# Reordering of the mixer's squared-output and gating stages, with renumbered semaphore waits, an earlier partial-product copy in the FFN, and a split final-norm sum

A Trainium2 kernel in raw Bass, reviewed for correctness before it was run.

## The reference

~~~python
import jax, jax.numpy as jnp
from jax import lax
import numpy as np
D_MODEL = 1024
BATCH = 1
SEQ = 512
DEPTH = 2
DEC_BATCH = 8
DEC_SEQ = 4
PAST_LEN = 4096
PAGE_SIZE = 128
N_MIXERS = 2
N_GLA = (DEPTH + 1) // 2
N_HGRN = DEPTH // 2
CHUNK = 64
GLA_HEADS = 4
GLA_KEY_DIM = D_MODEL // 2
GLA_VAL_DIM = D_MODEL
GLA_DK = GLA_KEY_DIM // GLA_HEADS
GLA_DV = GLA_VAL_DIM // GLA_HEADS
GLA_GATE_RANK = 16
GLA_GATE_NORM = 16.0
HGRN_EXPAND = 128
HGRN_HEADS = D_MODEL // HGRN_EXPAND
HGRN_F_DIM = D_MODEL
HGRN_I_DIM = D_MODEL
HGRN_DF = HGRN_F_DIM // HGRN_HEADS
HGRN_DI = HGRN_I_DIM // HGRN_HEADS
D_FF = 2816
PLE_DIM = 256
RMS_EPS = 1e-6
kernel_name = 'hybrid_gla_hgrn2_macaron_step'
def rms_norm(x, w):
    xf = x.astype(jnp.float32)
    y = xf * lax.rsqrt(jnp.mean(xf * xf, axis=-1, keepdims=True) + RMS_EPS)
    return (y * w.astype(jnp.float32)).astype(x.dtype)
def swiglu(h, w_gu, w_down):
    gate, up = jnp.split(h @ w_gu, 2, axis=-1)
    return (jax.nn.silu(gate) * up) @ w_down
def chunked_gated_linear_recurrence(q, k, v, g, s0, scale):
    B, T, H, K = q.shape
    V = v.shape[-1]
    c = min(CHUNK, T)
    n = -(-T // c)
    pad = n * c - T
    f32 = jnp.float32
    q, k, v, g = (a.astype(f32) for a in (q, k, v, g))
    if pad:
        pw = ((0, 0), (0, pad), (0, 0), (0, 0))
        q, k, v, g = (jnp.pad(a, pw) for a in (q, k, v, g))
    to_chunks = lambda a: jnp.moveaxis(a.reshape(B, n, c, H, a.shape[-1]), 1, 0)
    mask = jnp.tril(jnp.ones((c, c), dtype=bool))[None, :, :, None, None]
    def step(S, inp):
        qc, kc, vc, gc = inp
        b = jnp.cumsum(gc, axis=1)
        rel = b[:, :, None] - b[:, None, :]
        decay = jnp.exp(jnp.where(mask, rel, -jnp.inf))
        attn = jnp.einsum('bthk,bshk,btshk->bhts', qc, kc, decay) * scale
        o_intra = jnp.einsum('bhts,bshv->bthv', attn, vc)
        o_inter = jnp.einsum('bthk,bhkv->bthv', qc * jnp.exp(b), S) * scale
        b_last = b[:, -1]
        k_dec = kc * jnp.exp(b_last[:, None] - b)
        S_new = S * jnp.exp(b_last)[..., None] + jnp.einsum('bshk,bshv->bhkv', k_dec, vc)
        return S_new, o_intra + o_inter
    S, o = lax.scan(step, s0.astype(f32), (to_chunks(q), to_chunks(k), to_chunks(v), to_chunks(g)))
    o = jnp.moveaxis(o, 0, 1).reshape(B, n * c, H, V)[:, :T]
    return o, S.astype(s0.dtype)
def gla_mixer(u, w_in, w_gk_up, b_gk, gn, w_out, s0):
    B, T, _ = u.shape
    z = u @ w_in
    cuts = np.cumsum([GLA_KEY_DIM, GLA_KEY_DIM, GLA_VAL_DIM, GLA_VAL_DIM]).tolist()
    q, k, v, g, r = jnp.split(z, cuts, axis=-1)
    gk = jax.nn.log_sigmoid((r @ w_gk_up + b_gk).astype(jnp.float32)) / GLA_GATE_NORM
    heads = lambda a, d: a.reshape(B, T, GLA_HEADS, d)
    o, s = chunked_gated_linear_recurrence(heads(q, GLA_DK), heads(k, GLA_DK), heads(v, GLA_DV),
                                           heads(gk, GLA_DK), s0, GLA_DK ** -0.5)
    o = rms_norm(o.astype(u.dtype), gn) * jax.nn.silu(heads(g, GLA_DV))
    return o.reshape(B, T, GLA_VAL_DIM) @ w_out, s
def hgrn2_mixer(u, w_in, gn, w_out, lb, s0):
    B, T, _ = u.shape
    z = u @ w_in
    cuts = [HGRN_F_DIM, 2 * HGRN_F_DIM, 2 * HGRN_F_DIM + HGRN_I_DIM]
    q, f, i, g = jnp.split(z, cuts, axis=-1)
    q = jax.nn.silu(q)
    f = f.astype(jnp.float32)
    log_f = jnp.logaddexp(jnp.log(lb), jnp.log1p(-lb) + jax.nn.log_sigmoid(f))
    k = (1.0 - lb) * jax.nn.sigmoid(-f)
    heads = lambda a, d: a.reshape(B, T, HGRN_HEADS, d)
    o, s = chunked_gated_linear_recurrence(heads(q, HGRN_DF), heads(k, HGRN_DF), heads(i, HGRN_DI),
                                           heads(log_f, HGRN_DF), s0, 1.0)
    o = rms_norm(o.astype(u.dtype), gn) * jax.nn.silu(heads(g, HGRN_DI))
    return o.reshape(B, T, HGRN_I_DIM) @ w_out, s
def trunk(x, p, st_gla, st_hgrn, ffn1_norm, ffn1_w_gu, ffn1_w_down, mix_norm,
          gla_w_in, gla_w_gk_up, gla_b_gk, gla_gn, gla_w_out,
          hgrn_w_in, hgrn_gn, hgrn_w_out, hgrn_lower_bounds,
          ffn2_norm, ffn2_w_gu, ffn2_w_down, ple_norm, ple_w_gate, ple_w_proj, final_norm):
    lbs = jax.nn.softmax(hgrn_lower_bounds.astype(jnp.float32), axis=0)
    lbs = jnp.cumsum(lbs, axis=0) - lbs[0]
    new_gla, new_hgrn = [], []
    h = x
    for li in range(DEPTH):
        h = h + 0.5 * swiglu(rms_norm(h, ffn1_norm[li]), ffn1_w_gu[li], ffn1_w_down[li])
        u = rms_norm(h, mix_norm[li])
        j = li // N_MIXERS
        if li % N_MIXERS == 0:
            m, s = gla_mixer(u, gla_w_in[j], gla_w_gk_up[j], gla_b_gk[j], gla_gn[j], gla_w_out[j], st_gla[j])
            new_gla.append(s)
        else:
            m, s = hgrn2_mixer(u, hgrn_w_in[j], hgrn_gn[j], hgrn_w_out[j], lbs[li], st_hgrn[j])
            new_hgrn.append(s)
        h = h + m
        h = h + 0.5 * swiglu(rms_norm(h, ffn2_norm[li]), ffn2_w_gu[li], ffn2_w_down[li])
        gate = jax.nn.sigmoid(rms_norm(h, ple_norm[li]) @ ple_w_gate[li])
        h = h + gate * (p[li] @ ple_w_proj[li])
    return rms_norm(h, final_norm), jnp.stack(new_gla), jnp.stack(new_hgrn)
def setup_inputs(seed: int = 0) -> dict:
    key = jax.random.key(seed)
    ks = iter(jax.random.split(key, 40))
    nrm = lambda shape, scale: jax.random.normal(next(ks), shape, jnp.float32) * scale
    gain = lambda shape: 1.0 + nrm(shape, 0.02)
    D = D_MODEL
    gla_in_w = 2 * GLA_KEY_DIM + 2 * GLA_VAL_DIM + GLA_GATE_RANK
    hgrn_in_w = 2 * HGRN_F_DIM + 2 * HGRN_I_DIM
    return {
        'x_prompt': nrm((BATCH, SEQ, D), 1.0),
        'x_sample': nrm((DEC_BATCH, DEC_SEQ, D), 1.0),
        'state_gla': nrm((N_GLA, DEC_BATCH, GLA_HEADS, GLA_DK, GLA_DV), 0.5),
        'state_hgrn': nrm((N_HGRN, DEC_BATCH, HGRN_HEADS, HGRN_DF, HGRN_DI), 0.5),
        'p_prompt': nrm((DEPTH, BATCH, SEQ, PLE_DIM), 1.0),
        'p_sample': nrm((DEPTH, DEC_BATCH, DEC_SEQ, PLE_DIM), 1.0),
        'ffn1_norm': gain((DEPTH, D)),
        'ffn1_w_gu': nrm((DEPTH, D, 2 * D_FF), D ** -0.5),
        'ffn1_w_down': nrm((DEPTH, D_FF, D), D_FF ** -0.5),
        'mix_norm': gain((DEPTH, D)),
        'gla_w_in': nrm((N_GLA, D, gla_in_w), D ** -0.5),
        'gla_w_gk_up': nrm((N_GLA, GLA_GATE_RANK, GLA_KEY_DIM), GLA_GATE_RANK ** -0.5),
        'gla_b_gk': nrm((N_GLA, GLA_KEY_DIM), 0.1),
        'gla_gn': gain((N_GLA, GLA_DV)),
        'gla_w_out': nrm((N_GLA, GLA_VAL_DIM, D), GLA_VAL_DIM ** -0.5),
        'hgrn_w_in': nrm((N_HGRN, D, hgrn_in_w), D ** -0.5),
        'hgrn_gn': gain((N_HGRN, HGRN_DI)),
        'hgrn_w_out': nrm((N_HGRN, HGRN_I_DIM, D), HGRN_I_DIM ** -0.5),
        'hgrn_lower_bounds': nrm((DEPTH, HGRN_F_DIM), 0.1),
        'ffn2_norm': gain((DEPTH, D)),
        'ffn2_w_gu': nrm((DEPTH, D, 2 * D_FF), D ** -0.5),
        'ffn2_w_down': nrm((DEPTH, D_FF, D), D_FF ** -0.5),
        'ple_norm': gain((DEPTH, D)),
        'ple_w_gate': nrm((DEPTH, D, D), D ** -0.5),
        'ple_w_proj': nrm((DEPTH, PLE_DIM, D), PLE_DIM ** -0.5),
        'final_norm': gain((D,)),
    }
def reference(x_prompt, x_sample, state_gla, state_hgrn, p_prompt, p_sample,
              ffn1_norm, ffn1_w_gu, ffn1_w_down, mix_norm,
              gla_w_in, gla_w_gk_up, gla_b_gk, gla_gn, gla_w_out,
              hgrn_w_in, hgrn_gn, hgrn_w_out, hgrn_lower_bounds,
              ffn2_norm, ffn2_w_gu, ffn2_w_down, ple_norm, ple_w_gate, ple_w_proj, final_norm):
    weights = (ffn1_norm, ffn1_w_gu, ffn1_w_down, mix_norm,
               gla_w_in, gla_w_gk_up, gla_b_gk, gla_gn, gla_w_out,
               hgrn_w_in, hgrn_gn, hgrn_w_out, hgrn_lower_bounds,
               ffn2_norm, ffn2_w_gu, ffn2_w_down, ple_norm, ple_w_gate, ple_w_proj, final_norm)
    bp = x_prompt.shape[0]
    zero_gla = jnp.zeros((N_GLA, bp, GLA_HEADS, GLA_DK, GLA_DV), jnp.float32)
    zero_hgrn = jnp.zeros((N_HGRN, bp, HGRN_HEADS, HGRN_DF, HGRN_DI), jnp.float32)
    y_prompt, gla_prompt, hgrn_prompt = trunk(x_prompt, p_prompt, zero_gla, zero_hgrn, *weights)
    y_sample, gla_sample, hgrn_sample = trunk(x_sample, p_sample, state_gla, state_hgrn, *weights)
    return (y_prompt, y_sample, gla_prompt, gla_sample, hgrn_prompt, hgrn_sample)
_drawn_inputs = setup_inputs
def setup_inputs(seed=0):
    import zlib
    import numpy as np
    out = dict(_drawn_inputs(seed))
    spreads = {}
    factors = {'ffn1_norm': 3.729,
     'gla_gn': 15.034,
     'hgrn_gn': 57.296,
     'ffn2_norm': 6.566,
     'ple_norm': 64.0,
     'final_norm': 7.773}
    for name, (base, spread) in spreads.items():
        noise = np.random.default_rng([zlib.crc32(name.encode()), seed]).standard_normal(out[name].shape)
        drawn = base * np.exp(spread * noise) if base else spread * noise
        out[name] = __import__('jax').numpy.asarray(drawn.astype(out[name].dtype))
    for name, factor in factors.items():
        out[name] = (out[name] * factor).astype(out[name].dtype)
    return out
~~~

## The kernel before

This version passed the check below.

Parts that the change does not touch are left out, as marked.

~~~python
from contextlib import ExitStack
import concourse.bass as bass
from concourse import mybir
ALU = mybir.AluOpType
ACT = mybir.ActivationFunctionType
F32 = mybir.dt.float32
F32R = mybir.dt.float32r
U32 = mybir.dt.uint32
P = 128
D = 1024
KT_D = D // P
T_PROMPT = 512
N_SEQ, T_SEQ = 8, 4
T_SAMPLE = N_SEQ * T_SEQ
T = T_PROMPT + T_SAMPLE
HALF = T // 2
F_FF = 2816
NF = F_FF // P
PLE = 256
EPS = 1e-6
RING = 4
UNIT = 1024
ROW_GN = 9 * KT_D
ROW_BGK = ROW_GN + 3
ROW_LB = ROW_BGK + 4
VROWS = ROW_LB + 2 * KT_D
N_VEC_LOADS = 9
N_LN = 12
DOWN_KT = [(0, 8), (8, 16), (16, 22)]
PLAIN = 2
NK = NF - PLAIN
KH = KT_D // 2
UP_UNITS = 2 * PLAIN
DOWN_UNITS = 3 * KT_D
FFN_UNITS = UP_UNITS + DOWN_UNITS
CHUNK = 128
NCH = T_PROMPT // CHUNK
LEVELS = 7
REP = P // T_SAMPLE
LASTTILE = T - P
SROW = P - T_SAMPLE
VCOLS = 512
GLA_UNITS = [13, 12]
HGRN_UNITS = [16, 16]
OUT_UNITS = 8
PLE_GATE_UNITS, PLE_PROJ_UNITS = 8, 2
PLE_ORDER = [0, 1, None, None, 2, 3, 4, 5, 6, 7]
START = {}
# ... lines 49 to 61 left out
N_UNITS = _n
# ... lines 63 to 94 left out
GROUPS = [Group(gi) for gi in range(4)]
N_STATE = [0]
# ... lines 97 to 99 left out
N_HEADS = [0, 2, 4, 8, 12]
N_KD = [0, 1, 2, 4, 6]
SEQ_PARTS = [(0, 1, 2), (3, 4, 5), (6, 7)]
US_BANKS = [0, 6, 7]
V_BANKS = [0, 1, 2, 3, 7]
OUT_BANKS = [2, 4, 2, 4, 2, 0, 4, 6]
# ... lines 106 to 108 left out
def _build(nc, a, o, ctx):
    def sb(name, shape, dt=F32, where=ctx):
        return where.enter_context(nc.sbuf_tensor(name, shape, dt))
    ps = ctx.enter_context(nc.psum_tensor("ps", [P, 8, 512], F32))
    psf = ps[:].rearrange("p b n -> p (b n)")
    H = sb("h_resid", [P, KT_D, T])
    UH = sb("u_high", [P, KT_D, T], F32R)
    UL = sb("u_low", [P, KT_D, T], F32R)
    RAW = sb("w_raw", [P, RING, UNIT])
    WH = sb("w_high", [P, RING, UNIT], F32R)
    WL = sb("w_low", [P, RING, UNIT], F32R)
# ... lines 120 to 124 left out
    SEL = sb("sample_rows", [P, 2, T_SAMPLE])
# ... lines 126 to 133 left out
    DEC = sb("decay_chunk", [P, 4, NCH])
    DECS = sb("decay_seq", [P, 4, N_SEQ])
    with ExitStack() as region:
        HH = sb("hid_high", [P, NF, T], F32R, region)
        HL = sb("hid_low", [P, NF, T], F32R, region)
    with ExitStack() as region:
        sb("al6_free", [P, NF * T - 4 * 512 - 8 * KH * HALF], F32, region)
        SUM = sb("w_sums", [P, 4, 512], F32, region)
        TD = sb("u_diffs", [P, 4, 2, KH * HALF], F32R, region)
        HID = sb("hidden", [P, NF, T], F32, region)
    with ExitStack() as region:
        sb("al7_free", [P, NF * T - 8 * KH * HALF], F32, region)
        TDF = sb("u_diffs_full", [P, 4, 2, KH * HALF], F32, region)
    with ExitStack() as region:
        XIN = sb("x_tok", [P, 5, D], F32, region)
    with ExitStack() as region:
        YF = sb("y_feat", [P, KT_D, T], F32, region)
        YT = sb("y_tok", [P, 5, D], F32, region)
    with ExitStack() as region:
        PIN = sb("p_tok", [P, 5, PLE], F32, region)
        PH = sb("p_high", [P, 2, T], F32R, region)
        PL = sb("p_low", [P, 2, T], F32R, region)
        PT = sb("p_feat", [P, 2, T], F32, region)
        GT = sb("ple_gate", [P, KT_D, T], F32, region)
        PX = sb("ple_proj", [P, KT_D, T], F32, region)
    with ExitStack() as region:
        OHB = sb("o_high_b", [P, 4, T], F32R, region)
    with ExitStack() as region:
        Q = sb("q", [P, 4 * T], F32, region)
        K = sb("k", [P, 4 * T], F32, region)
        G = sb("gate_sum", [P, 4 * T], F32, region)
        V = sb("v_tok", [P, 5, VCOLS], F32, region)
        AT = sb("attn", [P, 16, P], F32, region)
        ATS = sb("attn_s", [P, 4, T_SAMPLE], F32, region)
        OG = sb("out_gate", [P, KT_D, T], F32, region)
        KTb = sb("k_tilde", [P, 2, 8 * P], F32, region)
        QTb = sb("q_tilde", [P, 2, 8 * P], F32, region)
        EX = sb("ex", [P, 4 * T], F32, region)
        EP = sb("ex_chunk", [P, 4 * T], F32, region)
    with ExitStack() as region:
# ... lines 174 to 176 left out
        KD = sb("kdec_tok", [P, 16, P], F32, region)
        S0 = sb("states_s", [P, N_SEQ, VCOLS], F32, region)
        sb("al_pad", [P, 2 * 8 * P + 4 * T - N_SEQ * VCOLS], F32, region)
        ST = sb("states", [P, 4, VCOLS], F32, region)
    with ExitStack() as region:
# ... lines 182 to 184 left out
        OL = sb("o_low", [P, KT_D, T], F32R, region)
    with ExitStack() as region:
        sb("al2_q", [P, 4 * T], F32, region)
        ORS = sb("head_rstd", [P, 4, T], F32, region)
    with ExitStack() as region:
        for nm, w in (("al4_q", 4 * T), ("al4_k", 4 * T), ("al4_g", 4 * T), ("al4_v", 5 * VCOLS)):
            sb(nm, [P, w], F32, region)
        OHA = sb("o_high_a", [P, 4, T], F32R, region)
    with ExitStack() as region:
        for nm, w in (("al5_q", 4 * T), ("al5_k", 4 * T), ("al5_g", 4 * T), ("al5_v", 5 * VCOLS)):
            sb(nm, [P, w], F32, region)
        GX = sb("gate_tmp", [P, 4 * T], F32, region)
    ROWS = rstd[0:VROWS, 0:P]
# ... lines 198 to 215 left out
    s = {n: ctx.enter_context(nc.semaphore(n)) for n in names}
# ... lines 217 to 231 left out
    RT = OG[:, KT_D - 1, :]
    LLB, L1M = lbd[:, 3, :], lbd[:, 1, :]
    WUP = KTb[:, 1, 0:512]
    KTS = tU[:, 0:P]
    QTS = tU[:, P:2 * P].rearrange("p (i t) -> p i t", i=2)
    SQ = G[:, 2 * T:2 * T + 1024].rearrange("p (i n) -> p i n", i=2)
    O2 = K[:, :].rearrange("p (j t) -> p j t", j=4)
    def KM(i):
        return G[:, 2 * T + i * 512:2 * T + (i + 1) * 512]
    KR = tG[:, 0:4 * P].rearrange("p (h j t) -> p h j t", h=4, j=REP)
    def view(ap, start, dims):
        ap = ap[:, 0:1]
        return bass.AP(ap.tensor, ap.offset + start, [list(ap.ap[0])] + [list(d) for d in dims])
    def odd_chunks(ap, step=1):
        return view(ap, P if step == 1 else 2 * P - 1, [(2 * P, 2), (step, P)])
    def chunk_of(t, x):
        return t[:, x * P:(x + 1) * P]
    def prompt_of(t, h):
        return t[:, h * T_PROMPT:(h + 1) * T_PROMPT]
    def sample_of(t, gr, h):
        t0 = gr.NH * T_PROMPT + h * T_SAMPLE
        return t[:, t0:t0 + T_SAMPLE]
    def samples(t, gr):
        return t[:, gr.NH * T_PROMPT:gr.NH * T]
    def key_half(t, gr, L, r):
        return view(t, r * (P + L), [(2 * P, 2 * gr.NH), (2 * L, 64 // L), (1, L)])
# ... lines 258 to 270 left out
    DK, EQ = EX[:, 0:2 * T], EX[:, 2 * T:4 * T]
# ... lines 272 to 274 left out
    S3, S1, S2, S4 = range(4)
    P7 = ssq[:, 0:HALF]
    def pair_slots(base, k):
        n = (base + 2 * k) % RING
# ... lines 279 to 282 left out
    def loads(n):
        return 16 * (n // RING + 1 + (NK // 2) * sum(n >= START["ffn", f] + UP_UNITS for f in range(4)))
    def half_slot(w, base, h, n=1):
        return w[:, (base + h // 2) % RING, (h % 2) * 512:(h % 2) * 512 + n * 512]
    def nth(F, per, k, i):
        return per * (NK * F + k) + i
    def prod_no(F, k, i):
        n = 7 * k + {"P1": 0, "P6": 2, "P2": 3, "P7": 4, "P5": 5, "P4": 6, "P3": 8}[i]
        return 7 * NK * F + min(max(n, 1), 7 * NK)
    block = ctx.enter_context(nc.Block())
    @block.sync
    def _(sp):
        def load_unit(base, i, j, src, nkt, width):
            n = base + j
            slot = n % RING
            if n >= RING:
                sp.wait_ge(s["lo_made"], n - RING + 1)
            sp.dma_start(RAW[:, slot, 0:nkt * width].rearrange("p (k n) -> p k n", k=nkt), src)\
              .then_inc(raw_sem[slot], 16)
        def cols(w, k0, k1, c0, n):
            v = w.rearrange("(k p) n -> p k n", p=P)
            return v[:, k0:k1, bass.ds(c0, n)]
        def ffn(F):
            l, base = F // 2, START["ffn", F]
            gu, dn = w_gu[F % 2][l], w_dn[F % 2][l]
            for j in range(UP_UNITS):
                load_unit(base, 0, j, cols(gu, 0, KT_D, (j // 2) * P + (j % 2) * F_FF, P), KT_D, P)
            for k in range(NK):
                g, u = pair_slots(base, k)
# ... lines 312 to 315 left out
                for slot, c0 in ((g, 0), (u, F_FF)):
                    sp.dma_start(RAW[:, slot, :].rearrange("p (k n) -> p k n", k=KT_D), cols(gu, 0, KT_D, c0 + (k + PLAIN) * P, P))\
                      .then_inc(raw_sem[slot], 16)
            for m in range(KT_D):
                for u, (k0, k1) in enumerate(DOWN_KT):
                    if m == 0 and u in (0, 2):
                        sp.wait_ge(s["sums_made"], nth(F, 3, NK - 2 + u // 2, 3))
                    load_unit(base + UP_UNITS, 0, m * 3 + u, cols(dn, k0, k1, m * P, P), k1 - k0, P)
        def token_loads():
            sp.dma_start(XIN[:, 0:4, :], a["x_prompt"][0].rearrange("(c p) d -> p c d", p=P)).then_inc(s["x_in"], 16)
# ... lines 326 to 400 left out
    def _(pe):
# ... lines 402 to 423 left out
        def norm(e, by_token=False):
            pe.wait_ge(s["ssq_added"], 8 * e + 8)
            pe.wait_ge(s["h_done"], 8 * e + 7)
            for hf in range(2):
# ... lines 428 to 508 left out
        def feature_tile(gr, j, n):
# ... lines 510 to 538 left out
            products(n % RING, KT_D, 0, KT_D, b, UH, UL,
                     before=wait_u(e) if j == 0 and gr.g == 0 else None,
                     cut=T_PROMPT // 2 if gr.has_r <= j < gr.nfeat else HALF).then_inc(s["mm_units"], 1)
            if j == 0 and gr.g == 0:
                norm(e, True)
# ... lines 544 to 638 left out
        def mix(gr):
# ... lines 640 to 645 left out
            def update(c):
                for h in range(NH):
                    mm = pe.matmul(ps[:, c % 2, h * gr.V:(h + 1) * gr.V], KD[:, h * NCH + c, :],
                                   V[:, c, h * gr.V:(h + 1) * gr.V], start=True, stop=True)
                mm.then_inc(s["u_mm"], 1)
            feature_tile(gr, gr.nfeat + 3, gr.g3_unit)
# ... lines 652 to 656 left out
            for j in range(4):
# ... lines 658 to 661 left out
                for c in range(NCH):
                    pe.matmul(ps[:, 4 + j, c * P:(c + 1) * P], V[:, c, j * P:(j + 1) * P], AT[:, h * NCH + c, :],
                              start=(c == 0), stop=False, skip_group_check=True)
            pe.wait_ge(s["kd_out"], N_KD[gi + 1])
            update(0)
# ... lines 667 to 670 left out
            for i in range(2):
                for h in range(NH):
                    hv = slice(h * gr.V, (h + 1) * gr.V)
                    for j in range(REP):
                        mm = pe.matmul(ps[32 * j:32 * j + 32, 2 + i, hv], sample_of(Q, gr, h), S0[:, 4 * i + j, hv],
                                       start=True, stop=True)
            mm.then_inc(s["sq_mm"], 1)
            for c in range(2, NCH):
# ... lines 679 to 685 left out
            def inter(j):
                h = j // gr.vt_per_head
                for c in range(1, NCH):
                    mm = pe.matmul(ps[:, 4 + j, c * P:(c + 1) * P], ST[:, c - 1, j * P:(j + 1) * P],
                                   chunk_of(Q, h * NCH + c), start=False, stop=(c == NCH - 1), skip_group_check=True)
                mm.then_inc(s["o_mm"], 1)
            inter(0)
# ... lines 693 to 695 left out
            for j in range(4):
                h = j // gr.vt_per_head
                pe.matmul(ps[:, 1, j * 32:(j + 1) * 32], V[0:T_SAMPLE, 4, j * P:(j + 1) * P], ATS[0:T_SAMPLE, h, :],
                          start=(j == 0), stop=False, skip_group_check=True)
            pe.wait_ge(s["sq_out"], gi + 1)
            for j in range(4):
                for i in range(2):
                    mm = pe.matmul(ps[:, 1, j * 32:(j + 1) * 32], SQ[:, i, j * P:(j + 1) * P], SEL[:, i, :],
                                   start=False, stop=(j == 3 and i == 1), skip_group_check=True)
            mm.then_inc(s["os_mm"], 1)
            inter(2)
            inter(3)
            for h in range(NH):
                vt = gr.vt_per_head
                pe.wait_ge(s["osq_made"], 5 * gi + (h + 1) * vt + 1)
                pe.wait_ge(s["og_pre"], 5 * gi + (h + 1) * vt + 1)
                for t0, t1, dst in ((0, T_PROMPT, ps[:, 4 + h, :]),
                                    (T_PROMPT, T, ps[:, 1, P + h * T_SAMPLE:P + (h + 1) * T_SAMPLE])):
                    for t in range(vt):
                        mm = pe.matmul(dst, ones[:, :], O2[:, h * vt + t, t0:t1], start=(t == 0), stop=(t == vt - 1))
            mm.then_inc(s["var_mm"], 1)
        def sequences(gr, part):
            gi, bs = gr.gi, SEQ_PARTS[part]
            if part == 0:
                pe.wait_ge(s["kmask_made"], 2 * gi + 2)
# ... lines 721 to 723 left out
            for h in range(gr.NH):
                hv = slice(h * gr.V, (h + 1) * gr.V)
                for b in bs:
                    rows = slice(32 * (b % 4), 32 * (b % 4) + 32)
                    mm = pe.matmul(ps[:, US_BANKS[b % 3], hv], KM(b // 4)[rows, h * P:(h + 1) * P], V[rows, 4, hv],
                                   start=True, stop=True)
            mm.then_inc(s["us_mm"], 1)
        def out_proj(l):
# ... lines 732 to 765 left out
        def turn_chunk(out, rows, c):
            if c % 2:
                return pe.matmul(out, rows, mirror[:, :], start=True, stop=True)
            return pe.transpose(out, rows, ident[:, :])
        def ple(l):
# ... lines 771 to 831 left out
        def turn_out(c, m):
            cols = P if c < 4 else T_SAMPLE
            pe.wait_ge(s["y_made"], m + 1)
            return pe.transpose(psf[0:cols, (2 * (c % 4)) * 512 + m * P:(2 * (c % 4)) * 512 + (m + 1) * P],
                                YF[:, m, c * P:c * P + cols], ident[:, :])
        for m in range(KT_D):
            for c in range(3):
                mm = turn_out(c, m)
                if m == KT_D - 1:
                    mm.then_inc(s["y_turned"], 1)
        pe.wait_ge(s["ssq_added"], 8 * 8 + 8)
        pe.wait_ge(s["ssq_turned"], 1)
        for c in range(5):
            cols = P if c < 4 else T_SAMPLE
            tokens = rstd[:, c // 2 * P:c // 2 * P + P] if c % 2 else ssq[:, c * P:c * P + cols]
            mm = pe.matmul(ps[0:cols, 6, c:c + 1], tokens, ones[:, 0:1], start=True, stop=True)
        mm.then_inc(s["norm_mm"], 1)
        for c in range(3, 5):
            if c == 3:
                pe.wait_ge(s["ln_done"], N_LN)
            else:
                pe.wait_ge(s["y_out_v"], 1)
            for m in range(KT_D):
                mm = turn_out(c, m)
            mm.then_inc(s["y_turned"], 1)
    @block.scalar
    def _(act):
        def high(n):
            slot = n % RING
            act.wait_ge(raw_sem[slot], loads(n))
            F = sum(n >= START["ffn", f] + UP_UNITS for f in range(4)) - 1
            j = n - START["ffn", max(F, 0)] - UP_UNITS
            if F >= 0 and j < RING:
                act.wait_ge(s["prod_mm"], prod_no(F, NK - 1, ("P2", "P5", "P3", "P4")[j]))
# ... lines 866 to 868 left out
        def square_out(e, m):
            act.wait_ge(s["h_done"], 8 * e + m + 1)
            act.wait_ge(s["ssq_added"], 8 * e + m - 1)
            act.activation((tG, tU)[m % 2][:, :], H[:, m, :], ACT.Square).then_inc(s["sq_done"], 1)
        def scaled_out(m):
            act.activation(YF[:, m, :], H[:, m, :], ACT.Copy, scale=gain_of(8, m)).then_inc(s["y_even"], 1)
            act.wait_ge(s["y_even"], m + 1)
            act.activation(odd_chunks(YF[:, m, :]), odd_chunks(H[:, m, :], -1), ACT.Copy, scale=gain_of(8, m))\
               .then_inc(s["y_made"], 1)
        def high_out(e, m):
            act.activation(UH[:, m, :], H[:, m, :], ACT.Copy, scale=gain_of(e, m)).then_inc(s["uh_done"], 1)
        def tile_out(e, m, mc):
            act.wait_ge(s["h_done"], m + (8 * e + 1))
            if not isinstance(m, int) or 8 * e + m >= 2:
                act.wait_ge(s["ssq_added"], m + (8 * e - 1))
            if not isinstance(m, int):
                act.wait_ge(s["pool_const"], 1)
            if e < 8:
                act.activation(flat_of(UH, m), flat_of(H, m), ACT.Copy,
                               scale=gain_of(e, m)).then_inc(s["uh_done"], 1)
            act.activation((tG, tU)[mc % 2][:, :], flat_of(H, m), ACT.Square).then_inc(s["sq_done"], 1)
        def gain_of(e, m):
            return gains[:, gain_row(e), m:m + 1] if isinstance(m, int) else \
                gains[:, gain_row(e), bass.ds(m, 1)]
        def norm(e, by_token=False):
            act.preload_act_table_set("natural_log_exp_and_others")
            act.wait_ge(s["norm_mm"], e + 1)
            if by_token:
                act.activation(rstdT[:, :], ps[:, 4, 300:305], ACT.Ln, bias=consts[:, 0:1], scale=1.0 / D).then_inc(s["ln_done"], 1)
            act.activation(halves(rstd[:, :]), pair(4), ACT.Ln, bias=consts[:, 0:1], scale=1.0 / D).then_inc(s["ln_done"], 1)
            done = e + 1 + (e > 0) + (e > 4)
            act.wait_ge(s["ln_done"], done)
            if by_token:
                act.activation(rstdT[:, :], rstdT[:, :], ACT.Exp, scale=-0.5)
            act.activation(rstd[:, :], rstd[:, :], ACT.Exp, scale=-0.5).then_inc(s["rstd_done"], 1)
        def ffn(F):
            base, e = START["ffn", F], 2 * F
# ... lines 906 to 931 left out
            def high_sum4(k):
                wait_free(k, "P3", 2)
                act.wait_ge(s["sums_made"], nth(F, 3, k, 3))
                act.activation(half_slot(WH, base, 5), SUM[:, S4, :], ACT.Copy).then_inc(s["sum_hi"], 1)
            def part_copy(k, i):
                b = 4 * (k % 2) + i
                act.wait_ge(s["prod_mm"], prod_no(F, k, ("P1", "P6")[i]))
# ... lines 939 to 946 left out
            def up_out(f):
# ... lines 948 to 950 left out
                act.wait_ge(s["pool_const"], 1)
                act.activation(halves(tU[:, :]), pair(4 * f + 2), ACT.Copy, scale=-1.0).then_inc(s["up_evicted"], 1)
            def silu(f):
                if f < PLAIN:
# ... lines 955 to 970 left out
            norm(e)
            for i, (t, sign) in enumerate(((T1, -1.0), (T2, -1.0), (T3, 1.0), (T4, -1.0))):
                act.wait_ge(s["diff_u"], 16 * F + 4 * i + 4)
                act.activation(TD[:, t, 0, :], TDF[:, t, 1, :], ACT.Copy, scale=sign).then_inc(s["diff_hi"], 1)
            high_rows(0)
            up_out(0)
            silu(0)
            high_sum2(0)
            high_sums(0)
            for k in range(NK):
                high_corner(k)
                if k == 0:
                    up_out(1)
                    silu(1)
                part_copy(k, 0)
                high_sum4(k)
                if k:
                    silu(k + PLAIN - 1)
                part_copy(k, 1)
                if k + 1 < NK:
                    high_rows(k + 1)
                else:
                    high(base + UP_UNITS)
                    for f in (0, 1):
# ... lines 995 to 1017 left out
        def features(gr):
            n = gr.start
            for j in range(gr.nfeat):
                ahead(n)
                if j == 0 and gr.g == 0:
                    norm(gr.norm, True)
                if not gr.gla and j == 4:
                    gate(gr)
# ... lines 1026 to 1142 left out
        def mix(gr):
# ... lines 1144 to 1156 left out
            for part in range(NH // 2):
                act.wait_ge(s["kd_turned"], N_KD[gi] + part + 1)
                act.activation(KD[:, 8 * part:8 * part + 8, :].rearrange("p x k -> p (x k)"), psf[:, 0:8 * P], ACT.Copy)\
                   .then_inc(s["kd_out"], 1)
            act.wait_ge(s["feat_out"], gr.feat0 + gr.nfeat + 4)
            act.activation(OG[:, 4 * gr.g:4 * gr.g + 4, :], OG[:, 4 * gr.g:4 * gr.g + 4, :], ACT.Silu).then_inc(s["og_silu"], 1)
            act.wait_ge(s["sq_mm"], gi + 1)
            act.wait_ge(s["dec_made"], 2 * gi + 2)
            act.activation(SQ, ps[:, 2:4, :], ACT.Copy).then_inc(s["sq_out"], 1)
            act.wait_ge(s["os_mm"], gi + 1)
            act.activation(O2[:, :, T_PROMPT:T], ps[:, 1, 0:P].rearrange("p (j t) -> p j t", j=4), ACT.Square)\
               .then_inc(s["osq_made"], 1)
            for j in range(4):
                act.wait_ge(s["o_mm"], 4 * gi + j + 1)
                act.activation(O2[:, j, 0:T_PROMPT], ps[:, 4 + j, :], ACT.Square).then_inc(s["osq_made"], 1)
            act.wait_ge(s["os_mm"], gi + 1)
            act.wait_ge(s["seqmask_made"], 2)
            for i in range(2):
                act.activation(KM(i)[:, 0:NH * P], ps[:, 0, 0:NH * P], ACT.Copy, scale=seqmask[:, i, 0:1])\
                   .then_inc(s["kmask_made"], 1)
            if gr.g == 1:
                act.wait_ge(s["og_made"], 2 * gi)
                act.wait_ge(s["og_made_p"], 2 * gi)
# ... lines 1180 to 1182 left out
            act.wait_ge(s["var_mm"], gi + 1)
            act.activation(ORS[:, 0:NH, 0:T_PROMPT], ps[:, 4:4 + NH, :], ACT.Ln, bias=consts[:, 0:1], scale=1.0 / gr.V)\
               .then_inc(s["var_ln"], 1)
            act.activation(ORS[:, 0:NH, T_PROMPT:T], ps[:, 1, P:P + NH * T_SAMPLE].rearrange("p (h t) -> p h t", h=NH),
                           ACT.Ln, bias=consts[:, 0:1], scale=1.0 / gr.V).then_inc(s["var_ln"], 1)
            act.wait_ge(s["var_ln"], 2 * gi + 2)
            for h in range(NH):
                act.activation(ORS[:, h, :], ORS[:, h, :], ACT.Exp, scale=-0.5).then_inc(s["ors_made"], 1)
        def out_high(l):
            for j in range(4):
                if j == 0:
                    act.wait_ge(s["og_pre"], 10 * l + 10)
                act.wait_ge(s["og_made" if j < 2 else "og_made_p"], 2 * (2 * l + 1) + j % 2 + 1)
                act.activation(OHB[:, j, :], OG[:, 4 + j, :], ACT.Copy).then_inc(s["out_hi"], 1)
# ... lines 1197 to 1202 left out
        def ple(l):
            e, n = 4 * l + 3, START["ple", l]
            def next_high(tiles):
                for k in tiles:
                    act.wait_ge(s["u_free"], k + 1)
                    high_out(e + 1, k)
            for i, m in enumerate(PLE_ORDER):
                last = l == 0 and m == KT_D - 1
                if not last:
# ... lines 1212 to 1283 left out
    def _(dve):
# ... lines 1285 to 1300 left out
        def ffn(F):
            base, e = START["ffn", F], 2 * F
            t1, t2 = slice(0, HALF), slice(HALF, T)
            def gate_out(f):
# ... lines 1305 to 1307 left out
                dve.wait_ge(s["rstd_done"], e + 1)
                dve.tensor_tensor(halves(tG[:, :]), pair(4 * f), halves(rstd[:, :]), ALU.mult).then_inc(s["tg_done"], 1)
            def diffs():
                def td(t, i):
# ... lines 1312 to 1326 left out
            def diffs_low():
                dve.wait_ge(s["diff_u"], 16 * F + 16)
                for i, (t, sign) in enumerate(((T1, -1.0), (T2, -1.0), (T3, 1.0), (T4, -1.0))):
                    dve.wait_ge(s["diff_hi"], 4 * F + i + 1)
                    dve.scalar_tensor_tensor(out=TD[:, t, 1, :], in0=TDF[:, t, 1, :], scalar=sign,
                                             in1=TD[:, t, 0, :].bitcast(F32), op0=ALU.mult, op1=ALU.subtract)\
                       .then_inc(s["diff_lo"], 1)
            def sums(k):
                g, u = pair_slots(base, k)
                for slot in (g, u):
# ... lines 1337 to 1366 left out
            def out11(k):
                dve.wait_ge(s["hid_mul"], NF * F + PLAIN + k)
                dve.wait_ge(s["prod_mm"], prod_no(F, k, "P2"))
                dve.tensor_tensor(tG[:, t1], ps[:, 4 * (k % 2), 0:HALF], rstd[:, t1], ALU.mult).then_inc(s["prod_out"], 1)
            def out22(k):
                b = 4 * (k % 2)
                dve.wait_ge(s["prod_mm"], prod_no(F, k, "P5"))
                dve.wait_ge(s["part_copied"], nth(F, 3, k, 3))
                dve.tensor_tensor(tU[:, t2], ps[:, b + 1, 0:HALF], P7, ALU.add).then_inc(s["prod_out"], 1)
            def out21(k):
                b = 4 * (k % 2)
                dve.wait_ge(s["prod_mm"], prod_no(F, k, "P4"))
                dve.tensor_tensor(tU[:, t1], ps[:, b + 2, 0:HALF], P7, ALU.add).then_inc(s["prod_out"], 1)
            def out12(k):
                dve.wait_ge(s["prod_mm"], prod_no(F, k, "P3"))
                dve.tensor_tensor(tG[:, t2], ps[:, 4 * (k % 2) + 1, 0:HALF], rstd[:, t2], ALU.mult).then_inc(s["prod_out"], 1)
            def last_hidden():
                dve.wait_ge(s["prod_out"], nth(F, 4, NK - 1, 4))
                dve.wait_ge(s["silu_done"], NF * (F + 1))
                dve.wait_ge(s["hid_mul"], NF * (F + 1) - 1)
                dve.tensor_tensor(HID[:, NF - 1, :], tG[:, :], tU[:, :], ALU.mult).then_inc(s["hid_mul"], 1)
            def hid_low(f):
                dve.wait_ge(s["hid_hi"], NF * F + f + 1)
# ... lines 1390 to 1446 left out
        def feature_out(gr, j, n, dst, scale=None):
# ... lines 1448 to 1450 left out
            if scale is None:
                dve.tensor_tensor(halves(dst), src, halves(rstd[:, :]), ALU.mult).then_inc(s["feat_out"], 1)
            else:
                dve.scalar_tensor_tensor(out=halves(dst), in0=src, scalar=scale, in1=halves(rstd[:, :]),
# ... lines 1455 to 1474 left out
        def features(gr):
# ... lines 1476 to 1479 left out
            if gr.gi == 1:
                dve.wait_ge(s["x_out"], 4)
                dve.tensor_copy(halves(G[:, 0:2 * T_PROMPT]), OG[:, 6:8, 0:T_PROMPT])
                dve.tensor_copy(halves(samples(G, gr)), OG[:, 6:8, T_PROMPT:T]).then_inc(s["x_made"], 1)
                dve.wait_ge(s["x_made"], 1)
            for j, (dst, h, scale) in enumerate(dests):
# ... lines 1486 to 1542 left out
        def diagonal(gr):
            dve.wait_ge(s["diag_mm"], gr.gi + 1)
            X = gr.NH * NCH
# ... lines 1546 to 1548 left out
        def level_out(gr, l):
# ... lines 1550 to 1553 left out
            if l == 0:
                S = T_SAMPLE
# ... lines 1556 to 1569 left out
            if l < 2:
                S = T_SAMPLE
# ... lines 1572 to 1644 left out
        def gate_end(gr):
# ... lines 1646 to 1648 left out
            for h in range(4):
                for g, x in zip(head_parts(G, gr, h), head_parts(GX, gr, h)):
                    ins = dve.scalar_tensor_tensor(out=g, in0=g, scalar=LLB[:, gr.h0 + h:gr.h0 + h + 1], in1=x,
                                                   op0=ALU.max, op1=ALU.add)
            ins.then_inc(s["gate_made"], 1)
        def mix(gr):
# ... lines 1655 to 1683 left out
            for c in range(1, NCH):
                dve.wait_ge(s["u_mm"], 4 * gi + c + 1)
                dve.wait_ge(s["s_made"], 4 * gi + c)
                for h in range(NH):
                    hv = slice(h * gr.V, (h + 1) * gr.V)
                    ins = dve.scalar_tensor_tensor(out=ST[:, c, hv], in0=ST[:, c - 1, hv], scalar=DEC[:, h, c:c + 1],
                                                   in1=ps[:, c % 2, hv], op0=ALU.mult, op1=ALU.add)
                ins.then_inc(s["s_made"], 1)
            dve.wait_ge(s["og_silu"], gi + 1)
            dve.wait_ge(s["os_mm"], gi + 1)
            dve.wait_ge(s["osq_made"], 5 * gi + 1)
            og4 = OG[:, 4 * gr.g:4 * gr.g + 4, :]
            o_s = ps[:, 1, 0:P].rearrange("p (j t) -> p j t", j=4)
            step = gr.vt_per_head
            for j in range(step):
                col = j if gr.gla else 2
                og = og4[:, j::step, T_PROMPT:T]
                ins = dve.scalar_tensor_tensor(out=og, in0=og, scalar=gn[:, col:col + 1], in1=o_s[:, j::step, :],
                                               op0=ALU.mult, op1=ALU.mult)
            ins.then_inc(s["og_pre"], 1)
            for j in range(4):
                col = j % 2 if gr.gla else 2
                og = og4[:, j, 0:T_PROMPT]
                dve.wait_ge(s["o_mm"], 4 * gi + j + 1)
                dve.wait_ge(s["osq_made"], 5 * gi + j + 2)
                dve.scalar_tensor_tensor(out=og, in0=og, scalar=gn[:, col:col + 1], in1=ps[:, 4 + j, :],
                                         op0=ALU.mult, op1=ALU.mult).then_inc(s["og_pre"], 1)
            if gr.g == 1:
                out_low(gr.layer, 0, 0, 2)
                out_low(gr.layer, 1, 2, 4)
            for j in range(2):
                og = OG[:, 4 * gr.g + j, :]
                dve.wait_ge(s["og_pre"], 5 * gi + j + 2)
                dve.wait_ge(s["ors_made"], N_HEADS[gi] + j // gr.vt_per_head + 1)
                dve.tensor_tensor(og, og, ORS[:, j // gr.vt_per_head, :], ALU.mult).then_inc(s["og_made"], 1)
        def sequences(gr, part):
            dve.wait_ge(s["us_mm"], 3 * gr.gi + part + 1)
            for b in SEQ_PARTS[part]:
                for h in range(gr.NH):
                    hv = slice(h * gr.V, (h + 1) * gr.V)
                    ins = dve.scalar_tensor_tensor(out=S0[:, b, hv], in0=S0[:, b, hv], scalar=DECS[:, h, b:b + 1],
                                                   in1=ps[:, US_BANKS[b % 3], hv], op0=ALU.mult, op1=ALU.add)
# ... lines 1726 to 1744 left out
        def ple(l):
            e, n = 4 * l + 3, START["ple", l]
            def residual(m):
# ... lines 1748 to 1750 left out
                dve.tensor_tensor(H[:, m, :], H[:, m, :], GT[:, m, :], ALU.add).then_inc(s["h_done"], 1)
            for i, m in enumerate(PLE_ORDER):
                last = l == 0 and m == KT_D - 1
                if not last:
                    ahead(n + i)
                if m == 0:
                    dve.wait_ge(s["p_turned"], l + 1)
                    for kt in range(2):
                        dve.tensor_copy(PT[:, kt, 0:T_PROMPT], ps[:, 6 + kt, :]).then_inc(s["p_feat"], 1)
                        dve.tensor_copy(PT[:, kt, T_PROMPT:T], ps[:, 1, p_sample_col(kt):p_sample_col(kt) + T_SAMPLE])\
                           .then_inc(s["p_feat"], 1)
                if m is not None:
# ... lines 1763 to 1772 left out
                    dve.wait_ge(s["rstd_done"], e + 1)
                    dve.tensor_tensor(halves(GT[:, m, :]), pair(2 * (m % 4)), halves(rstd[:, :]), ALU.mult).then_inc(s["ple_t"], 1)
                    if m == 0:
                        for kt in range(2):
# ... lines 1777 to 1791 left out
            if l == 0:
                ahead(n + len(PLE_ORDER) - 1)
        dve.memset(ones[:, :], 1.0).then_inc(s["dve_const"], 1)
        def x_out(m):
            dve.wait_ge(s["x_turned"], m + 1)
# ... lines 1797 to 1824 left out
            ffn(2 * l)
            if l == 1:
                bounds()
            for g in range(2):
                features(GROUPS[2 * l + g])
                mix(GROUPS[2 * l + g])
            out_proj(l)
            ffn(2 * l + 1)
            ple(l)
        dve.wait_ge(s["ssq_added"], 8 * 8 + 8)
        dve.tensor_copy(rstd[:, 0:2 * P].rearrange("p (a t) -> p a t", a=2), odd_chunks(ssq[:, :], -1)).then_inc(s["ssq_turned"], 1)
        dve.wait_ge(s["rstd_done"], 10)
        for c in (0, 2, 4):
            rows = P if c < 4 else T_SAMPLE
            dve.wait_ge(s["y_turned"], c + 1)
            dve.tensor_scalar(YT[0:rows, c, :], psf[0:rows, 1024 * (c % 4):1024 * (c % 4) + D], rstdT[0:rows, c:c + 1],
                              None, ALU.mult).then_inc(s["y_out_v"], 1)
    @block.gpsimd
    def _(pool):
        def square_in(e, m, mc, first):
            pool.wait_ge(s["sq_done"], m + (8 * e + 1))
            if first:
                pool.tensor_copy(ssq[:, :], (tG, tU)[mc % 2][:, :]).then_inc(s["ssq_added"], 1)
            else:
                pool.wait_ge(s["ssq_added"], m + 8 * e)
                pool.tensor_tensor(ssq[:, :], ssq[:, :], (tG, tU)[mc % 2][:, :], ALU.add).then_inc(s["ssq_added"], 1)
        def squares(e):
            for m in range(KT_D):
                square_in(e, m, m, m == 0)
        def ffn(F):
            for f in range(NF - 1):
                if f < PLAIN:
                    pool.wait_ge(s["up_evicted"], PLAIN * F + f + 1)
                else:
                    pool.wait_ge(s["prod_out"], nth(F, 4, f - PLAIN, 4))
                pool.wait_ge(s["silu_done"], NF * F + f + 1)
                pool.tensor_tensor(HID[:, f, :], tG[:, :], tU[:, :], ALU.mult).then_inc(s["hid_mul"], 1)
            squares(2 * F + 1)
        def mix(gr):
# ... lines 1864 to 1870 left out
            if gr.g == 0:
                pool.wait_ge(s["ssq_added"], 8 * gr.norm + 8)
            else:
                pool.wait_ge(s["lvl_mm"], LEVELS * gi)
            pool.memset(tU[:, 0:P], 0.0).then_inc(s["kt_zero"], 1)
            for l in range(LEVELS):
                n, L = LEVELS * gi + l, 1 << l
# ... lines 1878 to 1884 left out
                if l < 2:
                    pool.tensor_tensor(QTS[:, l, 0:NH * 16].rearrange("p (n l) -> p n l", l=L),
                                       sample_blocks(Q, gr, L)[1], sample_compact(EQ, gr, L), ALU.mult)
                for r in range(2):
                    ins = pool.tensor_tensor(compact(QTb[:, l % 2, :], gr, L, r), query_half(Q, gr, L, r),
                                             compact(EQ, gr, L, r), ALU.mult)
                ins.then_inc(s["qt_made"], 1)
            for j in (2, 3):
                og = OG[:, 4 * gr.g + j, :]
                pool.wait_ge(s["og_pre"], 5 * gi + j + 2)
                pool.wait_ge(s["ors_made"], N_HEADS[gi] + j // gr.vt_per_head + 1)
                pool.tensor_tensor(og, og, ORS[:, j // gr.vt_per_head, :], ALU.mult).then_inc(s["og_made_p"], 1)
        pool.memset(ident[:, :], 0.0).then_inc(s["pc"], 1)
        pool.memset(mirror[:, :], 0.0).then_inc(s["pc"], 1)
        pool.memset(masks[:], 1.0).then_inc(s["pc"], 1)
        pool.memset(seqmask[:], 1.0).then_inc(s["pc"], 1)
        pool.memset(SEL[:], 0.0).then_inc(s["pc"], 1)
        pool.memset(consts[:, 0:1], EPS).then_inc(s["pc"], 1)
        pool.memset(consts[:, 1:2], 1.0).then_inc(s["pool_const"], 1)
# ... lines 1904 to 1908 left out
        for l in range(LEVELS):
            L = 1 << l
# ... lines 1911 to 1938 left out
_INS = ["x_prompt", "x_sample", "state_gla", "state_hgrn", "p_prompt", "p_sample", "ffn1_norm", "ffn1_w_gu",
# ... lines 1940 to 1942 left out
_OUTS = [("y_p", (1, T_PROMPT, D)), ("y_s", (N_SEQ, T_SEQ, D)), ("gla_p", (1, 1, 4, 128, 256)),
         ("gla_s", (1, N_SEQ, 4, 128, 256)), ("hgrn_p", (1, 1, 8, 128, 128)), ("hgrn_s", (1, N_SEQ, 8, 128, 128))]
def kernel(**inputs):
# ... lines 1946 to 1951 left out
    for name in _INS:
        x = _np.ascontiguousarray(inputs[name])
        arrays[f"in_{name}_dram"] = x
        a[name] = nc.dram_tensor(f"in_{name}_dram", x.shape, _mybir.dt.from_np(x.dtype), kind="ExternalInput").ap()
    for name, shape in _OUTS:
        o[name] = nc.dram_tensor(f"out_{name}_dram", shape, _mybir.dt.float32, kind="ExternalOutput").ap()
# ... lines 1958 to 1961 left out
~~~

## The change

The change shortens stalls in three places. In each mixer group, the prompt tiles 0 and 1 are squared and gated before the sample part, matching the order in which TensorE delivers them; `part_no` and `SAMPLE_PART` renumber the counts, and each variance matmul waits only for the parts it needs. In the FFN, the first partial-product copy moves ahead of the second plain feature. In the final norm, the last squared tile goes straight from `tU` into an accumulating matmul, so GpSimd no longer adds it to `ssq`.

~~~diff
--- before.py
+++ after.py
@@ -288,8 +288,11 @@
         return per * (NK * F + k) + i
     def prod_no(F, k, i):
         n = 7 * k + {"P1": 0, "P6": 2, "P2": 3, "P7": 4, "P5": 5, "P4": 6, "P3": 8}[i]
         return 7 * NK * F + min(max(n, 1), 7 * NK)
+    SAMPLE_PART = 3
+    def part_no(j):
+        return j + 1 if j < 2 else j + 2
     block = ctx.enter_context(nc.Block())
     @block.sync
     def _(sp):
         def load_unit(base, i, j, src, nkt, width):
@@ -706,10 +709,10 @@
             inter(2)
             inter(3)
             for h in range(NH):
                 vt = gr.vt_per_head
-                pe.wait_ge(s["osq_made"], 5 * gi + (h + 1) * vt + 1)
-                pe.wait_ge(s["og_pre"], 5 * gi + (h + 1) * vt + 1)
+                pe.wait_ge(s["osq_made"], 5 * gi + max(part_no((h + 1) * vt - 1), SAMPLE_PART))
+                pe.wait_ge(s["og_pre"], 5 * gi + part_no(h))
                 for t0, t1, dst in ((0, T_PROMPT, ps[:, 4 + h, :]),
                                     (T_PROMPT, T, ps[:, 1, P + h * T_SAMPLE:P + (h + 1) * T_SAMPLE])):
                     for t in range(vt):
                         mm = pe.matmul(dst, ones[:, :], O2[:, h * vt + t, t0:t1], start=(t == 0), stop=(t == vt - 1))
@@ -838,14 +841,19 @@
             for c in range(3):
                 mm = turn_out(c, m)
                 if m == KT_D - 1:
                     mm.then_inc(s["y_turned"], 1)
-        pe.wait_ge(s["ssq_added"], 8 * 8 + 8)
-        pe.wait_ge(s["ssq_turned"], 1)
-        for c in range(5):
-            cols = P if c < 4 else T_SAMPLE
-            tokens = rstd[:, c // 2 * P:c // 2 * P + P] if c % 2 else ssq[:, c * P:c * P + cols]
-            mm = pe.matmul(ps[0:cols, 6, c:c + 1], tokens, ones[:, 0:1], start=True, stop=True)
+        pe.wait_ge(s["ssq_added"], 8 * 8 + 7)
+        for i, sums in enumerate((ssq, tU)):
+            if i:
+                pe.wait_ge(s["sq_done"], 8 * 8 + 8)
+            pe.wait_ge(s["ssq_turned"], i + 1)
+            for c in range(5):
+                cols = P if c < 4 else T_SAMPLE
+                t0 = (2 * i + c // 2) * P
+                tokens = rstd[:, t0:t0 + P] if c % 2 else sums[:, c * P:c * P + cols]
+                mm = pe.matmul(ps[0:cols, 6, c:c + 1], tokens, ones[:, 0:1], start=(i == 0 and c == 0), stop=(i == 1 and c == 4),
+                               skip_group_check=True)
         mm.then_inc(s["norm_mm"], 1)
         for c in range(3, 5):
             if c == 3:
                 pe.wait_ge(s["ln_done"], N_LN)
@@ -978,12 +986,12 @@
             high_sum2(0)
             high_sums(0)
             for k in range(NK):
                 high_corner(k)
+                part_copy(k, 0)
                 if k == 0:
                     up_out(1)
                     silu(1)
-                part_copy(k, 0)
                 high_sum4(k)
                 if k:
                     silu(k + PLAIN - 1)
                 part_copy(k, 1)
@@ -1162,12 +1170,13 @@
             act.activation(OG[:, 4 * gr.g:4 * gr.g + 4, :], OG[:, 4 * gr.g:4 * gr.g + 4, :], ACT.Silu).then_inc(s["og_silu"], 1)
             act.wait_ge(s["sq_mm"], gi + 1)
             act.wait_ge(s["dec_made"], 2 * gi + 2)
             act.activation(SQ, ps[:, 2:4, :], ACT.Copy).then_inc(s["sq_out"], 1)
-            act.wait_ge(s["os_mm"], gi + 1)
-            act.activation(O2[:, :, T_PROMPT:T], ps[:, 1, 0:P].rearrange("p (j t) -> p j t", j=4), ACT.Square)\
-               .then_inc(s["osq_made"], 1)
             for j in range(4):
+                if j == 2:
+                    act.wait_ge(s["os_mm"], gi + 1)
+                    act.activation(O2[:, :, T_PROMPT:T], ps[:, 1, 0:P].rearrange("p (j t) -> p j t", j=4), ACT.Square)\
+                       .then_inc(s["osq_made"], 1)
                 act.wait_ge(s["o_mm"], 4 * gi + j + 1)
                 act.activation(O2[:, j, 0:T_PROMPT], ps[:, 4 + j, :], ACT.Square).then_inc(s["osq_made"], 1)
             act.wait_ge(s["os_mm"], gi + 1)
             act.wait_ge(s["seqmask_made"], 2)
@@ -1689,32 +1698,35 @@
                     ins = dve.scalar_tensor_tensor(out=ST[:, c, hv], in0=ST[:, c - 1, hv], scalar=DEC[:, h, c:c + 1],
                                                    in1=ps[:, c % 2, hv], op0=ALU.mult, op1=ALU.add)
                 ins.then_inc(s["s_made"], 1)
             dve.wait_ge(s["og_silu"], gi + 1)
-            dve.wait_ge(s["os_mm"], gi + 1)
-            dve.wait_ge(s["osq_made"], 5 * gi + 1)
             og4 = OG[:, 4 * gr.g:4 * gr.g + 4, :]
             o_s = ps[:, 1, 0:P].rearrange("p (j t) -> p j t", j=4)
             step = gr.vt_per_head
-            for j in range(step):
-                col = j if gr.gla else 2
-                og = og4[:, j::step, T_PROMPT:T]
-                ins = dve.scalar_tensor_tensor(out=og, in0=og, scalar=gn[:, col:col + 1], in1=o_s[:, j::step, :],
-                                               op0=ALU.mult, op1=ALU.mult)
-            ins.then_inc(s["og_pre"], 1)
+            def sample_part():
+                dve.wait_ge(s["os_mm"], gi + 1)
+                dve.wait_ge(s["osq_made"], 5 * gi + SAMPLE_PART)
+                for j in range(step):
+                    col = j if gr.gla else 2
+                    og = og4[:, j::step, T_PROMPT:T]
+                    ins = dve.scalar_tensor_tensor(out=og, in0=og, scalar=gn[:, col:col + 1], in1=o_s[:, j::step, :],
+                                                   op0=ALU.mult, op1=ALU.mult)
+                ins.then_inc(s["og_pre"], 1)
             for j in range(4):
+                if j == 2:
+                    sample_part()
                 col = j % 2 if gr.gla else 2
                 og = og4[:, j, 0:T_PROMPT]
                 dve.wait_ge(s["o_mm"], 4 * gi + j + 1)
-                dve.wait_ge(s["osq_made"], 5 * gi + j + 2)
+                dve.wait_ge(s["osq_made"], 5 * gi + part_no(j))
                 dve.scalar_tensor_tensor(out=og, in0=og, scalar=gn[:, col:col + 1], in1=ps[:, 4 + j, :],
                                          op0=ALU.mult, op1=ALU.mult).then_inc(s["og_pre"], 1)
             if gr.g == 1:
                 out_low(gr.layer, 0, 0, 2)
                 out_low(gr.layer, 1, 2, 4)
             for j in range(2):
                 og = OG[:, 4 * gr.g + j, :]
-                dve.wait_ge(s["og_pre"], 5 * gi + j + 2)
+                dve.wait_ge(s["og_pre"], 5 * gi + SAMPLE_PART)
                 dve.wait_ge(s["ors_made"], N_HEADS[gi] + j // gr.vt_per_head + 1)
                 dve.tensor_tensor(og, og, ORS[:, j // gr.vt_per_head, :], ALU.mult).then_inc(s["og_made"], 1)
         def sequences(gr, part):
             dve.wait_ge(s["us_mm"], 3 * gr.gi + part + 1)
@@ -1830,10 +1842,12 @@
                 mix(GROUPS[2 * l + g])
             out_proj(l)
             ffn(2 * l + 1)
             ple(l)
-        dve.wait_ge(s["ssq_added"], 8 * 8 + 8)
+        dve.wait_ge(s["ssq_added"], 8 * 8 + 7)
         dve.tensor_copy(rstd[:, 0:2 * P].rearrange("p (a t) -> p a t", a=2), odd_chunks(ssq[:, :], -1)).then_inc(s["ssq_turned"], 1)
+        dve.wait_ge(s["sq_done"], 8 * 8 + 8)
+        dve.tensor_copy(rstd[:, 2 * P:4 * P].rearrange("p (a t) -> p a t", a=2), odd_chunks(tU[:, :], -1)).then_inc(s["ssq_turned"], 1)
         dve.wait_ge(s["rstd_done"], 10)
         for c in (0, 2, 4):
             rows = P if c < 4 else T_SAMPLE
             dve.wait_ge(s["y_turned"], c + 1)
@@ -1848,9 +1862,9 @@
             else:
                 pool.wait_ge(s["ssq_added"], m + 8 * e)
                 pool.tensor_tensor(ssq[:, :], ssq[:, :], (tG, tU)[mc % 2][:, :], ALU.add).then_inc(s["ssq_added"], 1)
         def squares(e):
-            for m in range(KT_D):
+            for m in range(KT_D if e < 8 else KT_D - 1):
                 square_in(e, m, m, m == 0)
         def ffn(F):
             for f in range(NF - 1):
                 if f < PLAIN:
@@ -1890,9 +1904,9 @@
                                              compact(EQ, gr, L, r), ALU.mult)
                 ins.then_inc(s["qt_made"], 1)
             for j in (2, 3):
                 og = OG[:, 4 * gr.g + j, :]
-                pool.wait_ge(s["og_pre"], 5 * gi + j + 2)
+                pool.wait_ge(s["og_pre"], 5 * gi + part_no(j))
                 pool.wait_ge(s["ors_made"], N_HEADS[gi] + j // gr.vt_per_head + 1)
                 pool.tensor_tensor(og, og, ORS[:, j // gr.vt_per_head, :], ALU.mult).then_inc(s["og_made_p"], 1)
         pool.memset(ident[:, :], 0.0).then_inc(s["pc"], 1)
         pool.memset(mirror[:, :], 0.0).then_inc(s["pc"], 1)
~~~

## The check

The check is the build for the chip, then a run in the instruction-level simulator with its race detector on. The run must end, and the outputs must be finite and agree with the reference within bounds. The ways it can end:

A. it passes
B. a data race: two accesses to the same memory (SBUF, PSUM or DRAM) that nothing orders, a PSUM bank conflict among them
C. a semaphore race: a wait that different increments can meet, or an increment or clear that is not ordered with a wait and can change what the wait sees
D. deadlock or hang: instructions wait on each other for ever, whether the build finds the cycle, the simulator stops, or the run times out
E. NaN or inf turns up in an output or on the way
F. wrong values: finite, but they differ from the reference by more than the check allows
G. a read of memory that was never written or still holds another tile's data, or an access out of bounds
H. the build refuses the kernel: no space, an operand or instruction that the hardware rules do not allow, or a check of the builder such as low-precision accumulation
I. the chip stops the program with an error

## The review, before the run

**Variance matmuls after the reorder (most risk).** DVE now increments `og_pre` in the order j=0 (1), j=1 (2), sample (3), j=2 (4), j=3 (5). ACT increments `osq_made` in the same order.

The `osq_made` wait is sound. With GLA (two heads, two tiles each) it gives 3 and 5. With HGRN (four heads, one tile each) it gives 3, 3, 4, 5. Every `O2` column a head reads has been written by then.

The `og_pre` wait is now `5 * gi + part_no(h)`: 1 and 2 for GLA, and 1, 2, 4, 5 for HGRN. That covers the DVE read of `ps[:, 4 + h, :]`. The same loop body also writes `ps[:, 1, P + h * T_SAMPLE:...]` in bank 1. `sample_part()` on DVE reads `o_s = ps[:, 1, 0:P]`, also in bank 1, and posts only count 3.

For h=0 the PE has waited for `osq_made` 3 and `og_pre` 1. DVE's sample read is released by the same `osq_made` 3 and follows `og_pre` 2. Neither waits for the other. GLA h=1 (`og_pre` 2, `osq_made` 5) and HGRN h=1 (`og_pre` 2) are also open, because `osq_made` 4 and 5 come from ACT and say nothing of DVE.

The old wait, `(h + 1) * vt + 1` with the sample part first, was at least 2 and so closed this. The columns are disjoint (0:128 against 128 and up), but the Trainium skill's PSUM page says two engines collide per bank and quadrant even at disjoint columns, reads against reads included. The kernel respects that elsewhere: DVE waits for `osq_made` before reading a bank that ACT only reads.

By rough timing the DVE read ends well before the PE reaches bank 1, since inter(2), inter(3) and the 512-column matmuls come first. Only a detector that demands an ordering edge would report it.

**Banks 6 and 7 after a GLA group.** The old last wait was `og_pre` 5, so DVE's reads of `ps[:, 6]` and `ps[:, 7]` were finished before the PE left `mix`. It is now 2. `sequences` writes `US_BANKS = [0, 6, 7]`. Its visible wait, `kmask_made`, covers only ACT. Hidden waits or an intervening `feat_out` wait may close this.

**Other `og_pre` readers.** DVE's j=0,1 multiply waits for `SAMPLE_PART`, which covers both tiles and the sample. Pool's j=2,3 waits for 4 and 5. Totals stay 5 per group, so `10 * l + 10` holds.

**`O2` over `K`.** ACT now writes tiles 0 and 1 before `os_mm`. In GLA, tile 1 covers K columns 544:1056, including sample columns 1024:1056. DVE's earlier reads of K precede `s_made`, on which the inter matmuls must depend. This looks safe.

**Deadlock in `mix`.** `sq_out` still precedes the new waits on ACT, and os_mm needs only that from this stretch. inter(1) must lie in the gap before the os matmuls. No cycle is visible.

**FFN reorder.** `part_copy(0, 0)` needs P1 of k=0, which uses banks 0–3 of plain feature 0. `up_out(1)` reads banks 6 and 7. A cycle appears only if P1 waits for both `up_evicted` counts; the bank layout suggests it does not.

**Final norm.**
- Pool adds seven tiles, so `ssq_added` ends at 71, and both visible waits ask for 71.
- Tile 7 goes to `tU` (7 % 2 = 1). ACT's write waits for count 70, so Pool has finished with tile 5.
- `sq_done` reaches 72.
- `rstd[:, 2P:4P]` ends at 512, below 544, and the `t0` indices match the DVE copies.
- Bank 6 is free, because the earlier `y_made` wait of 8 implies the last residual.
- The single `start` at c=0 covers all four quadrants of the bank. Later columns overwrite on the first pass and add on the second.

**Numerics.** The sum is only regrouped, in fp32.

The least trust belongs to `pe.wait_ge(s["og_pre"], 5 * gi + part_no(h))`.

A 0.32, B 0.57, C 0.02, D 0.05, E 0.01, F 0.01, G 0.01, H 0.01, I 0.00

Forecast: B

## The result

The version failed with a data race.

~~~text
PsumBankConflict: PSUM bank conflict (core 0): PE WRITE(ps) and the earlier DVE READ(ps) both use PSUM bank 1, partitions 0-31, and nothing orders them: the earlier instruction is DVE instruction #468 and engine PE is only synchronized with DVE instructions through #465. Two engines may not access one 2048-byte PSUM bank within the same 32-partition quadrant at the same time, reads included and whether or not their bytes overlap (here partitions 0-127 on DVE and 0-127 on PE): the bank is one single-ported RAM per partition and the hardware does not arbitrate. On trn2 the NEFF runs to completion and NRT reports TRAINIUM_NC_ERROR_TYPE_PSUM_COLLISION (NRT_EXEC_COMPLETED_WITH_ERR, code 1004), a colliding read can return corrupted data and a colliding Activation or DVE write is mostly dropped; measured for every pairing of a PE write, an Activation read or write and a DVE read or write in one block, clean across quadrants and across banks. Order the two with a semaphore wait, or put them on different banks. (neuron-cc's scheduler fences such pairs, in a pass concourse does not run; Tile serializes the accesses to each PSUM bank.)
Prior Instruction I-24223 : DVE TensorScalarPtr out=[dt.float32@out_gate_set+1056:[[4352, 128], [1088, 2], [1, 32]]] in=[dt.float32@out_gate_set+1056:[[4352, 128], [1088, 2], [1, 32]], dt.float32@vectors_set+73:[[95, 128], [1, 1]], dt.float32@ps_set+544:[[4096, 128], [64, 2], [1, 32]]] op0=AluOpType.mult reverse0=False op1=AluOpType.mult reverse1=False apply_transpose=False is_tensor_scalar_addr=False is_scalar_tensor_tensor=True is_tensor_tensor_scan=False negate_second_output=False  update:S[og_pre]++1
Current Instruction I-4813 :  PE Matmult out=[dt.float32@ps_set+640:[[4096, 128], [1, 32]]] in=[dt.float32@k_set+512:[[2176, 128], [1, 32]], dt.float32@ones_set:[[128, 128], [1, 128]]] start_tensor_calc=True stop_tensor_calc=False tile_size=(128, 128) tile_position=(0, 0) 
~~~

## The repair

A later version passed the same check. Against the failing version:

~~~diff
--- before.py
+++ after.py
@@ -705,19 +705,19 @@
                 for i in range(2):
                     mm = pe.matmul(ps[:, 1, j * 32:(j + 1) * 32], SQ[:, i, j * P:(j + 1) * P], SEL[:, i, :],
                                    start=False, stop=(j == 3 and i == 1), skip_group_check=True)
             mm.then_inc(s["os_mm"], 1)
             inter(2)
             inter(3)
             for h in range(NH):
                 vt = gr.vt_per_head
                 pe.wait_ge(s["osq_made"], 5 * gi + max(part_no((h + 1) * vt - 1), SAMPLE_PART))
-                pe.wait_ge(s["og_pre"], 5 * gi + part_no(h))
+                pe.wait_ge(s["og_pre"], 5 * gi + max(part_no((h + 1) * vt - 1), SAMPLE_PART))
                 for t0, t1, dst in ((0, T_PROMPT, ps[:, 4 + h, :]),
                                     (T_PROMPT, T, ps[:, 1, P + h * T_SAMPLE:P + (h + 1) * T_SAMPLE])):
                     for t in range(vt):
                         mm = pe.matmul(dst, ones[:, :], O2[:, h * vt + t, t0:t1], start=(t == 0), stop=(t == vt - 1))
             mm.then_inc(s["var_mm"], 1)
         def sequences(gr, part):
             gi, bs = gr.gi, SEQ_PARTS[part]
             if part == 0:
                 pe.wait_ge(s["kmask_made"], 2 * gi + 2)
~~~

## Why

The fault is the renumbered wait in the variance loop on TensorE:

`pe.wait_ge(s["og_pre"], 5 * gi + part_no(h))`

The change moves DVE's sample part from first to third. DVE's increments of `og_pre` in one group are now tile 0 (1), tile 1 (2), sample part (3), tile 2 (4), tile 3 (5). For `h = 0` the new wait asks only for count 1.

That count covers the first destination in the loop body. `ps[:, 4 + h, :]` was last read by DVE for tile j = h, and `part_no(h)` is that tile's count. The second destination, `ps[:, 1, P + h * T_SAMPLE:P + (h + 1) * T_SAMPLE]`, lies in bank 1. `sample_part()` reads `o_s = ps[:, 1, 0:P]` from the same bank, and it has finished only at count 3.

The other wait does not help. `osq_made` at `SAMPLE_PART` is ACT's increment after its square of bank 1. It releases PE and DVE alike, and no edge runs from DVE's read to PE's write.

The operand offsets in the message fit:

- The PE output starts at `ps_set+640`, which is 512 + 128: bank 1, column `P`, so h = 0.
- Its moving operand starts at `k_set+512`, tile 0 of `O2` at `T_PROMPT`. `start_tensor_calc=True stop_tensor_calc=False` is the first of two products, so this is a GLA group.
- The DVE operand `out_gate_set+1056` is 544 + 512: tile 1 at `T_PROMPT`, with step 1088, two tiles. No offset of 4 tiles is added, so `gr.g` is 0, and with GLA that is group 0.
- `ps_set+544` is column 32 of bank 1, so this is the second and last instruction of `sample_part()`. It is the one that carries `update:S[og_pre]++1`.

If DVE's numbers count only its engine instructions, #468 and #467 are the sample part, #466 is tile 1 and #465 is tile 0. "only synchronized with DVE instructions through #465" is then exactly `og_pre >= 1`. The columns are disjoint, but the bank is shared.

Before the change the sample part came first and the wait was `(h + 1) * vt + 1`, at least 2, so every head's wait covered count 1.

The repair changes one line: the wait becomes `5 * gi + max(part_no((h + 1) * vt - 1), SAMPLE_PART)`. For GLA that is 3 and 5; for HGRN it is 3, 3, 4 and 5. Every head now waits for the sample part, and also for the prompt read of its own bank. This is a real ordering edge from DVE's read to PE's write, so it cures the race.

The repaired version still has the new order on ACT and DVE, the moved `part_copy(k, 0)`, the new Pool wait and the split final norm. It passed with them, so none of them is a fault in itself; the new DVE order fails only together with a wait that does not reach the sample part's count.

The raised wait also restores count 5 at the end of a GLA group. DVE's reads of banks 6 and 7 are therefore finished before PE leaves `mix`, as they were before the change. Whether `sequences`, which writes banks 6 and 7, would have raced under the failing wait is not settled. The run stopped at bank 1, and lines between the two are left out. The HGRN heads were not reached either.

## On a chip

It could do harm if the two accesses overlap in time: the Trainium skill's PSUM page says that a PE write and a VectorE read in one bank and quadrant raise a collision error even at disjoint columns, and that the read mostly returns wrong data, here the sample gating. PE first issues the head's prompt matmuls while DVE is free to read, so an overlap is not certain, and no timing is shown.

## The review in hindsight

The forecast was right, and the cause was the line named as deserving the least trust. The step that decided it was to list both destinations of the loop body rather than one. For `h = 0`, count 1 covers `ps[:, 4 + h, :]`, while bank 1 may still be read by `sample_part()`, which "posts only count 3". The second decisive step was to ask which engine posts `osq_made`, and to find that it releases PE and DVE without ordering them: "Neither waits for the other."

The remark "By rough timing the DVE read ends well before the PE reaches bank 1" rests on the order of PE's instructions and gives no durations, and was not needed for the forecast. The message does name the DVE read as the earlier access, but shows no times. The suspicion about banks 6 and 7 was rightly left open. The repair's wait of 5 for the last GLA head restores the old cover there, but no run shows whether a fault existed.

## What to carry to other kernels

When a change reorders the steps that post one counting semaphore, recompute what each waiter's number now covers, and list every buffer and PSUM bank read or written behind that wait, not only the one that the new number was derived from. Two engines released by the same third engine's increment are not ordered with each other by it. In PSUM make the check per bank and quadrant: disjoint columns do not help, and reads count too.
